# Transformer layer: gated linear attention, gMLP, feed-forward and gated per-layer embeddings

A Trainium2 kernel in raw Bass for eight cores, and a series of changes to it. Each change is traced through the code, then its result is given.

The kernel carries nine tiles of 128 tokens through projections, attention and spatial mixing, a feed-forward block, and a tail in which `gate`, `pe` and `mix` add a gated embedding to `h[t]`. Matmuls and, apart from those of `S.dmaT`, transposes run on the tensor engine into eight PSUM banks; the scalar and vector engines evacuate them, and the sync, scalar and GpSimd queues issue the DMAs. `Sched` appends every operation with the `Buf` objects it reads and writes; `flush` derives dependencies in append order, `_order` chooses an issue order, and `_emit` places semaphore waits. A writer waits for a buffer's last writer and all its readers, while a reader waits only for the last writer. In the tail, `pebank` rotates over six banks, and tiles from `ZT` up move their scaled result to an SBUF buffer from `zbuf`.

## The inputs

The reference program's inputs, by name, type and shape, before any split over the cores:

~~~text
x_prompt: float32 [4, 2048, 2048]
x_sample: float32 [128, 8, 2048]
state_gla: float32 [1, 128, 4, 128, 256]
p_prompt: float32 [1, 4, 2048, 256]
p_sample: float32 [1, 128, 8, 256]
g_mix: float32 [1, 2048]
w_in: float32 [1, 2048, 5136]
w_a2: float32 [1, 16, 512]
b_a: float32 [1, 512]
g_gla_norm: float32 [1, 4, 256]
g_gmlp_ln: float32 [1, 1024]
b_gmlp_ln: float32 [1, 1024]
w_s: float32 [1, 8, 128, 128]
b_s: float32 [1, 8, 128]
g_gmlp_out: float32 [1, 1024]
w_out: float32 [1, 2048, 2048]
g_ffn: float32 [1, 2048]
w_ffn_in: float32 [1, 2048, 11264]
w_ffn_out: float32 [1, 5632, 2048]
w_ple: float32 [1, 256, 2048]
g_ple: float32 [1, 2048]
g_ple_gate: float32 [1, 2048]
w_ple_gate: float32 [1, 2048, 2048]
g_final: float32 [2048]
~~~

## The kernel

This version passes the check below. Parts that the changes do not touch are left out, as marked.

~~~python
import numpy as np
import concourse.bass as bass
import concourse.mybir as mybir
from concourse.bass_utils import run_bass_kernel_spmd
from contextlib import ExitStack
import types
F32 = mybir.dt.float32
BF16 = mybir.dt.bfloat16
AF = mybir.ActivationFunctionType
ALU = mybir.AluOpType
AX = mybir.AxisListType
D = 2048
NPT = 8
NT = 9
NTOK = NT * 128
NPREV = 8
DFF = 5632
NFB = DFF // 512
EPS = 1e-6
T_V, T_R, T_U, T_VG = 0, 2, 4, 6
REORDER = True
SLACK = 0.5
TABLE = 1.3
VF = 3
SAMPLE_BOOST = 0.0
LAT = 0.3
DMA_RATE = 3.2e5
def _snap(fn, depth=0):
    if not isinstance(fn, types.FunctionType) or depth > 4:
        return fn
# ... lines 31 to 34 left out
    for c in cl:
# ... lines 36 to 42 left out
        cells.append(types.CellType(v))
    g = types.FunctionType(fn.__code__, fn.__globals__, fn.__name__, fn.__defaults__, tuple(cells))
    g.__kwdefaults__ = fn.__kwdefaults__
    return g
class Buf:
    __slots__ = ("name", "w", "r", "dsem", "dcnt", "dcls", "alias", "dead")
    def __init__(self, name):
        self.name = name
        self.w = {}
        self.r = {}
        self.dsem = None
        self.dcnt = 0
        self.dcls = None
        self.alias = None
        self.dead = False
class Op:
    __slots__ = ("kind", "e", "fn", "reads", "writes", "kb", "cost", "prev", "nb", "boost", "tab", "dl")
    def __init__(self, kind, e, fn, reads, writes, kb, cost, prev, nb, boost):
        self.boost = boost
        self.tab = None
        self.dl = None
        self.kind, self.e, self.fn, self.reads, self.writes = kind, e, fn, reads, writes
        self.kb, self.cost, self.prev, self.nb = kb, cost, prev, nb
class Sched:
    def __init__(self, nc, es):
        self.nc = nc
        self.es = es
        self.eng = {"pe": nc.tensor, "act": nc.scalar, "dve": nc.vector, "pool": nc.gpsimd, "sp": nc.sync}
        self.sem = {e: es.enter_context(nc.semaphore("sem_" + e)) for e in self.eng}
        self.cnt = {e: 0 for e in self.eng}
        self.waited = {e: {} for e in self.eng}
        self.dsems = []
        self.pend = []
        self.efree = {}
        self.nsem = 0
        self.nb = 0
        self.space = []
        self.bst = 0.0
        self.dl = None
    def buf(self, name, rng=None):
        b = Buf(name)
        if rng is not None:
            tid, lo, hi = rng
            b.alias = [o for (t2, l2, h2, o) in self.space if t2 != tid and l2 < hi and lo < h2]
            self.space.append((tid, lo, hi, b))
        return b
    def bufs(self, n, name, rngs=None):
        return [self.buf("%s%d" % (name, i), None if rngs is None else rngs[i]) for i in range(n)]
    def _touch(self, bl):
        prev = []
        for b in bl:
            if b.dead:
                raise RuntimeError("buffer %s is used after its memory was given away" % b.name)
            if b.alias:
                prev.extend(b.alias)
                for o in b.alias:
                    o.dead = True
                b.alias = None
        return prev
    def op(self, e, fn, reads=(), writes=(), cost=None, boost=0.0, tab=None):
        if cost is None:
            cost = {"pe": 0.6, "act": 0.6, "dve": 0.7, "pool": 1.2, "sp": 0.2}[e]
        prev = self._touch(list(reads) + list(writes))
        self.pend.append(Op("op", e, _snap(fn), list(reads), list(writes), None, float(cost), prev, 0, boost + self.bst))
        self.pend[-1].tab = tab
        self.pend[-1].dl = self.dl
    def dma(self, e, out, in_, reads=(), writes=(), key=None, after=(), boost=0.0):
        kb = key if key is not None else (writes[0] if writes else reads[0])
        nb = 4.0
        for s in in_.shape:
            nb *= s
        prev = self._touch(list(reads) + list(writes)) + [b for b in after]
        self.pend.append(Op("dma", e, (out, in_), list(reads), list(writes), kb, 2.6, prev, nb, boost + self.bst))
        self.pend[-1].dl = self.dl
    def dmaT(self, out, in_, reads=(), writes=()):
        nb = 2.0 * in_.shape[0] * in_.shape[1]
        prev = self._touch(list(reads) + list(writes))
        self.pend.append(Op("dma", "sp", (out, in_, True), list(reads), list(writes), writes[0], 4.0, prev, nb, self.bst))
        self.pend[-1].dl = self.dl
    def _wait(self, e, deps):
        w = self.waited[e]
        for sem, val in deps.items():
            if w.get(sem, 0) < val:
                self.eng[e].wait_ge(sem, val)
                w[sem] = val
    def _deps(self, o):
        deps = {}
        def add(d):
            for s, v in d.items():
                if deps.get(s, 0) < v:
                    deps[s] = v
        for b in o.reads:
            add(b.w)
        for b in o.writes:
            add(b.w)
            add(b.r)
        for b in o.prev:
            add(b.w)
            add(b.r)
        if o.e == "pe":
            deps.pop(self.sem["pe"], None)
        return deps
    def _commit(self, tok, reads, writes):
        s, v = tok
        for b in reads:
            if b.r.get(s, 0) < v:
                b.r[s] = v
        for b in writes:
            b.w = {s: v}
            b.r = {}
    def _emit(self, o):
        e = o.e
        if o.kind == "op":
            self._wait(e, self._deps(o))
            ins = o.fn()
            self.cnt[e] += 1
            ins.then_inc(self.sem[e], 1)
            self._commit((self.sem[e], self.cnt[e]), o.reads, o.writes)
            return
        kb = o.kb
        cls = "sw" if e == "pool" else "hw"
        if kb.dsem is not None and kb.dcls != cls:
            raise RuntimeError("buffer %s used as DMA key from both DGE kinds" % kb.name)
        if kb.dsem is None:
            self.nsem += 1
            kb.dsem = self.es.enter_context(self.nc.semaphore("ds%s%d" % (cls, self.nsem)))
            kb.dcls = cls
            self.dsems.append(kb)
        self._wait(e, self._deps(o))
        kb.dcnt += 16
        if len(o.fn) == 3:
            self.eng[e].dma_start(out=o.fn[0], in_=o.fn[1], transpose=True).then_inc(kb.dsem, 16)
        else:
            self.eng[e].dma_start(out=o.fn[0], in_=o.fn[1]).then_inc(kb.dsem, 16)
        self._commit((kb.dsem, kb.dcnt), o.reads, o.writes)
    def flush(self):
        ops = self.pend
        self.pend = []
        n = len(ops)
        if n == 0:
            return
        lastw, readers, lastkey = {}, {}, {}
        deps = [set() for _ in range(n)]
        for i, o in enumerate(ops):
            d = deps[i]
            for b in o.prev:
                if id(b) in lastw:
                    d.add(lastw[id(b)])
                d.update(readers.get(id(b), ()))
            for b in o.reads:
                if id(b) in lastw:
                    d.add(lastw[id(b)])
            for b in o.writes:
                if id(b) in lastw:
                    d.add(lastw[id(b)])
                d.update(readers.get(id(b), ()))
            if o.kb is not None:
                if id(o.kb) in lastkey:
                    d.add(lastkey[id(o.kb)])
                lastkey[id(o.kb)] = i
            for b in o.reads:
                readers.setdefault(id(b), []).append(i)
            for b in o.writes:
                lastw[id(b)] = i
                readers[id(b)] = []
            d.discard(i)
        order = list(range(n))
        if REORDER:
            order = self._order(ops, deps)
        for i in order:
            self._emit(ops[i])
    def _order(self, ops, deps):
        n = len(ops)
        users = [[] for _ in range(n)]
        ndep = [len(d) for d in deps]
        for i, d in enumerate(deps):
            for j in d:
                users[j].append(i)
        bl = [0.0] * n
        for i in range(n - 1, -1, -1):
            m = 0.0
            for u in users[i]:
                if bl[u] > m:
                    m = bl[u]
            own = ops[i].cost + (ops[i].nb / DMA_RATE if ops[i].kind == "dma" else 0.0)
            bl[i] = own + m + (LAT if users[i] else 0.0) + ops[i].boost
        efree = dict(self.efree)
        fin = [0.0] * n
        order = []
        slack = 0.0 if any(o.dl is not None for o in ops) else SLACK
        ready = {i: 0.0 for i in range(n) if ndep[i] == 0}
        while ready:
            bt = None
            cand = []
            for i, rt in ready.items():
# ... lines 238 to 240 left out
                u = t
                if ops[i].tab is not None and ops[i].tab != efree.get("table"):
                    t += TABLE
                cand.append((t, u, i))
                if bt is None or t < bt:
                    bt = t
            best = None
# ... lines 248 to 290 left out
    def finish(self):
        self.flush()
        deps = {self.sem[e]: self.cnt[e] for e in self.eng if self.cnt[e] > 0}
        for kb in self.dsems:
            deps[kb.dsem] = kb.dcnt
        for e in self.eng:
            self._wait(e, dict(deps))
class Region:
    tid = 0
    def __init__(self, t, lo, hi):
        self.t, self.lo, self.hi = t, lo // 4, hi // 4
        self.l, self.r = self.lo, self.hi
    def T(self, shape, dt, side="l"):
        p = shape[0]
        n = 1
        for s in shape[1:]:
            n *= s
        words = (n * (2 if dt == BF16 else 4) + 3) // 4
        words = (words + 7) // 8 * 8
        if side == "l":
            off = self.l
            self.l += words
        else:
            self.r -= words
            off = self.r
        assert self.l <= self.r, "region overflow: %d bytes over" % ((self.l - self.r) * 4)
        ap = self.t[0:p, off:off + words]
        if dt == BF16:
            ap = ap.bitcast(BF16)
        ap = ap[:, 0:n]
        if len(shape) == 3:
            ap = ap.rearrange("p (a b) -> p a b", a=shape[1])
        elif len(shape) == 4:
            ap = ap.rearrange("p (a b c) -> p a b c", a=shape[1], b=shape[2])
        Region.tid += 1
        return ap, (Region.tid, off * 4, (off + words) * 4)
    def mark(self):
        return (self.l, self.r)
    def release(self, m):
        self.l, self.r = m
def part(rng, off, n):
    return (rng[0], rng[1] + off, rng[1] + off + n)
def c_act(n, ptr=0):
    return 0.19 + 0.00083 * n + 0.09 * ptr
def c_dve(n, rate=1):
    return 0.15 + n / (960.0 * rate)
def c_pool(n):
    return 0.1 + 0.0024 * n
def c_mm(k, n):
    return k * max(0.06, n / 2400.0 + 0.0025)
TAB = {AF.Exp: "exp", AF.Ln: "exp", AF.Silu: "silu", AF.Gelu_apprx_tanh: "gelu", AF.Sigmoid: "sig"}
def build_nc():
    nc = bass.Bass("TRN2", target_bir_lowering=False)
    def din(name, shape):
        return nc.dram_tensor(name, list(shape), F32, kind="ExternalInput").ap()
    def dout(name, shape):
        return nc.dram_tensor(name, list(shape), F32, kind="ExternalOutput").ap()
# ... lines 348 to 371 left out
    w_pg = din("w_pg", [4, 4, 128, 2048])
    g_fin = din("g_fin", [D])
    y = dout("y", [NTOK, D])
    spo = dout("spo", [128, 4, 256])
    sso = dout("sso", [16, 128, 4, 256])
    vso = dout("vso", [128, 1024])
    with ExitStack() as es:
        S = Sched(nc, es)
        KB = 1024
        TOTAL = 207 * KB
        arena = nc.alloc_sbuf_tensor("arena", [128, TOTAL // 4], F32)
        RO = Region(arena, 0, 18 * KB)
        RM = Region(arena, 18 * KB, 36 * KB)
        RC = Region(arena, 0, 36 * KB)
        RA = Region(arena, 36 * KB, 72 * KB)
        RING = [Region(arena, (72 + 16 * i) * KB, (88 + 16 * i) * KB) for i in range(4)]
        MI = Region(arena, 136 * KB, TOTAL)
        pf = [es.enter_context(nc.psum_tensor("pf%d" % i, [128, 512], F32)) for i in range(6)]
        for i in range(6, 8):
            pf.append(es.enter_context(nc.psum_tensor("pf%d" % i, [128, 512], F32)))
        pb = [pf[i][:].bitcast(BF16) for i in range(6, 8)]
        Bpf = S.bufs(8, "pf")
        Bpb = Bpf[6:8]
        rr = {"pf": 0, "pb": 0}
        held = set()
        def nextpf():
            while True:
                i = rr["pf"]
                rr["pf"] = (i + 1) % 6
                if Bpf[i] not in held:
                    return pf[i], Bpf[i]
        def nextpb():
            i = rr["pb"]
            rr["pb"] = (i + 1) % 2
            return pb[i], Bpb[i]
        def run_streams(*gens):
            gl = [g for g in gens if g is not None]
            while gl:
                for g in list(gl):
                    try:
                        next(g)
                    except StopIteration:
                        gl.remove(g)
        def ACT(out, in_, func, reads, writes, n, ptr=0, **kw):
            S.op("act", lambda: nc.scalar.activation(out=out, in_=in_, func=func, **kw), reads=reads, writes=writes,
                 cost=c_act(n, ptr) + (0.17 if "accum_out" in kw else 0.0), tab=TAB.get(func))
        def ACOPY(out, in_, reads, writes, n):
            S.op("act", lambda: nc.scalar.copy(out=out, in_=in_), reads=reads, writes=writes, cost=c_act(n))
        def DCOPY(out, in_, reads, writes, n, rate=1):
            S.op("dve", lambda: nc.vector.tensor_copy(out=out, in_=in_), reads=reads, writes=writes, cost=c_dve(n, rate))
        def TT(out, a, b, op, reads, writes, n, rate=1):
            S.op("dve", lambda: nc.vector.tensor_tensor(out=out, in0=a, in1=b, op=op), reads=reads, writes=writes,
                 cost=c_dve(n, rate))
        def PTT(out, a, b, op, reads, writes, n):
            S.op("pool", lambda: nc.gpsimd.tensor_tensor(out=out, in0=a, in1=b, op=op), reads=reads, writes=writes,
                 cost=c_pool(n))
        def STT(out, a, s, b, op0, op1, reads, writes, n):
            S.op("dve", lambda: nc.vector.scalar_tensor_tensor(out=out, in0=a, scalar=s, in1=b, op0=op0, op1=op1),
                 reads=reads, writes=writes, cost=c_dve(n))
        def TS(out, a, s1, s2, op0, op1, reads, writes, n, rate=1):
            if s2 is None:
                S.op("dve", lambda: nc.vector.tensor_scalar(out=out, in0=a, scalar1=s1, scalar2=None, op0=op0),
                     reads=reads, writes=writes, cost=c_dve(n, rate))
            else:
                S.op("dve", lambda: nc.vector.tensor_scalar(out=out, in0=a, scalar1=s1, scalar2=s2, op0=op0, op1=op1),
                     reads=reads, writes=writes, cost=c_dve(n, rate))
        def RSTD(out, in_, reads, writes):
            S.op("act", lambda: nc.scalar.activation(out=out, in_=in_, func=AF.Sqrt, bias=EPS, scale=1.0), reads=reads, writes=writes,
                 cost=0.2, tab="sqrt")
            S.op("dve", lambda: nc.vector.reciprocal(out=out, in_=out), reads=writes, writes=writes, cost=0.17)
        def MM(jobs, reads, writes, cost):
            def f():
                for (o, l, r, st, sp_) in jobs:
                    ins = nc.tensor.matmul(o, lhsT=l, rhs=r, start=st, stop=sp_)
                return ins
            S.op("pe", f, reads=reads, writes=writes, cost=cost)
        def dense(out_ap, lhs, rhs, nk, reads, writes, n):
            MM([(out_ap, lhs(k), rhs(k), k == 0, k == nk - 1) for k in range(nk)], reads, writes, c_mm(nk, n))
        def TRN(jobs, reads, writes):
            def f():
                for (o, i) in jobs:
                    ins = nc.tensor.transpose(out=o, in_=i, identity=ident)
                return ins
            S.op("pe", f, reads=list(reads) + [Bid], writes=writes, cost=0.066 * len(jobs))
        ring_tile = []
        for i in range(4):
# ... lines 458 to 463 left out
        def ring_load(i, src, tag, after=()):
            t, lo, hi = ring_tile[i]
            Region.tid += 1
            b = S.buf("w_" + tag, (Region.tid, lo, hi))
            S.dma("pool", t.rearrange("p (q k) n -> p q (k n)", q=4), src.rearrange("q p n -> p q n"), writes=[b],
                  key=ring_key[i], after=after)
            return t, b
        def win(i, c, tag, after=()):
            return ring_load(i, w_tok[c], tag, after)
        def win_ch(i, src, tag, after=((), (), (), ())):
            lo = ring_tile[i][1]
            Region.tid += 1
            t4 = ring_tile[i][0].rearrange("p k n -> p (k n)").rearrange("p (c k n) -> p c k n", c=4, k=16)
            bs = S.bufs(4, "w_%s_" % tag, [(Region.tid, lo + 4096 * c, lo + 4096 * (c + 1)) for c in range(4)])
            for c in range(4):
                S.dma("pool", t4[:, c, :, :], src[c], writes=[bs[c]], key=chkey[i][c], after=after[c])
            return t4, bs
        def bcast(gt, Bg, vec):
            S.dma("sp", gt, vec.partition_broadcast(128), writes=[Bg])
# ... lines 483 to 491 left out
        BET = S.buf("ET", r_)
        def asel(ap, B, pattern, base, cm, op=ALU.is_ge, fill=0.0):
            S.op("pool", lambda: nc.gpsimd.affine_select(out=ap, in_=ap, pattern=pattern, compare_op=op, fill=fill,
                                                          base=base, channel_multiplier=cm), writes=[B], cost=0.5)
        def pset(ap, B, v):
            S.op("pool", lambda: nc.gpsimd.memset(ap, v), writes=[B], cost=0.3)
        def dset(ap, B, v, cost=0.2):
            S.op("dve", lambda: nc.vector.memset(ap, v), writes=[B], cost=cost)
# ... lines 500 to 559 left out
        def norm_p1(src, Bsrc, gain, Bg, xn, Bxn, ss, Bss):
            Bxn = list(Bxn)
            ACT(xn, src, AF.Square, Bsrc, Bxn + [Bss], D, scale=float(D) ** -0.5, accum_out=ss[:, 0:1])
            RSTD(ss[:, 1:2], ss[:, 0:1], [Bss], [Bss])
            STT(xn, src, ss[:, 1:2], gain, ALU.mult, ALU.mult, list(Bsrc) + [Bss, Bg], Bxn, D)
        def norm_p2(xn, Bxn, dst, Bdst, eng=("act", "dve")):
            Bxn = list(Bxn)
            for half in range(2):
                bank, Bb = nextpb()
                TRN([(bank[:, j * 128:(j + 1) * 128], xn[:, (half * 8 + j) * 128:(half * 8 + j + 1) * 128]) for j in range(8)],
                    [Bxn[half % len(Bxn)]], [Bb])
                src = bank[:].rearrange("p (k t) -> p k t", k=8)
                if eng[half] == "act":
                    ACOPY(dst(half), src, [Bb], [Bdst[half]], 1024)
                else:
                    DCOPY(dst(half), src, [Bb], [Bdst[half]], 1024, 2)
        def trans_to(jobs_src, Bsrc, dst, Bdst, eng, n):
            bank, Bb = nextpb()
            TRN([(bank[:, j * 128:(j + 1) * 128], s) for j, s in enumerate(jobs_src)], Bsrc, [Bb])
# ... lines 579 to 609 left out
        BUT = S.bufs(4, "UT", [part(r_, 1024 * i, 1024) for i in range(4)])
# ... lines 611 to 648 left out
        def xload(src, row, nbuf, boost=0.0):
            i = xcnt[0] % nbuf
            xcnt[0] += 1
            S.dma("sp", xs[i], src[row * 128:(row + 1) * 128, :], writes=[Bxs[i]], boost=boost)
            return xs[i], Bxs[i]
# ... lines 654 to 665 left out
        def scan(c, n, mask, Bm, dec=None):
            la, Bla = (dec or dec_p)[2:4]
            S.op("dve", lambda: nc.vector.tensor_tensor_scan(out=la[:, c, 0:n], data0=mask[:, 0:n], data1=la[:, c, 0:n],
                                                             initial=0.0, op0=ALU.mult, op1=ALU.add),
                 reads=[Bla[c], Bm], writes=[Bla[c]], cost=0.15 + 2 * n / 960.0)
        W = {}
# ... lines 672 to 686 left out
        def xnorm_p1(x_, Bx_, xn, Bxn, ss, Bss):
            Bxn = list(Bxn)
            ACT(xn, x_, AF.Square, [Bx_], Bxn + [Bss], D, scale=float(D) ** -0.5, accum_out=ss[:, 0:1])
            RSTD(ss[:, 1:2], ss[:, 0:1], [Bss], [Bss])
            STT(xn, x_, ss[:, 1:2], gmix, ALU.mult, ALU.mult, [Bx_, Bss] + Bgmix, Bxn, D)
        def prev_norm(n_):
            t = porder[n_]
            x_, Bx_ = px[n_]
            xnorm_p1(x_, Bx_, xnP[:, t, :], [BxnP[t]], sw[n_ % 4], Bsw[n_ % 4])
            norm_p2(xnP[:, t, :], [BxnP[t]], lambda hf: apT[:, psl(t), hf * 8:(hf + 1) * 8, :], BapT[t],
                    ("dve", "dve"))
# ... lines 698 to 742 left out
            def s_part(d):
                MM([(sb_[h // 2][0][:, (h % 2) * 256:(h % 2 + 1) * 256], UT[:, d % 4, h * 128:(h + 1) * 128],
                     Wv[h // 2][0][:, d, (h % 2) * 256:(h % 2 + 1) * 256], d == 0 and h % 2 == 0, d == 15 and h % 2 == 1)
                    for h in range(4)], [BUT[d % 4], Wv[0][1], Wv[1][1]], [sb_[0][1], sb_[1][1]], c_mm(4, 256))
# ... lines 747 to 766 left out
        def main_norm_gen():
            for n_, t in enumerate([8, 0, 1, 2, 3, 4, 5, 6, 7]):
                x_, Bx_ = xload(xm, t, 4)
                xn = aT[:, t, :, :].rearrange("p k j -> p (k j)")
                xnorm_p1(x_, Bx_, xn, BaT[t], sw[n_ % 4], Bsw[n_ % 4])
                norm_p2(xn, BaT[t], lambda hf: aT[:, t, hf * 8:(hf + 1) * 8, :], BaT[t], ("act", "dve"))
                yield
                yield
# ... lines 775 to 796 left out
        def kv_of(t):
            if t == 8:
                return kTs, qTs, 0, BkT[2], BqT[2], ktoks, [Bktoks], vtoks, Bvtoks
            return (kT, qT, t * 128, BkT[t // 4], BqT[t // 4], ktok[:, t, :], [Bktok[t // 2]], vtok[:, t, :], Bvtok[t])
# ... lines 801 to 856 left out
        def tok_proj(t, w):
            bank, Bb = nextpf()
            dense(bank[:], lambda k: aT[:, ph(t), k, :], lambda k: w[0][:, k, :], 16, [w[1]] + BaT[t], [Bb], 512)
            return bank, Bb
        def pair(shape, dt, name, nsub=None, side="r", reg=None, n=2):
            ts, Bs = [], []
            for i in range(n):
                t_, r_ = (reg or MI).T(shape, dt, side)
                ts.append(t_)
                Bs.append(S.buf("%s%d" % (name, i), r_) if nsub is None else S.bufs(nsub, "%s%d_" % (name, i), [r_] * nsub))
            return ts, Bs
        def v_tile(t):
            v_, Bv_ = kv_of(t)[7], kv_of(t)[8]
            for half in range(2):
                bank, Bb = tok_proj(t, Wv[half])
                ACOPY(v_[:, half * 512:(half + 1) * 512], bank[:], [Bb], [Bv_[half]], 512)
                yield
        def att(t, dst, Bdst):
            kx, qx, c0, Bk, Bq = kv_of(t)[0:5]
            ab, Bab = nextpf()
            M, BM = (blk, Bblk) if t == 8 else (tri, Btri)
            MM([(ab[:, h * 128:(h + 1) * 128], kx[:, h, c0:c0 + 128], qx[:, h, c0:c0 + 128], True, True) for h in range(4)],
               Bk + Bq, [Bab], 0.26)
            TT(dst, ab[:].rearrange("p (h t) -> p h t", h=4), M.unsqueeze(1).to_broadcast([128, 4, 128]), ALU.mult,
               [Bab, BM], [Bdst], 512)
# ... lines 882 to 1039 left out
        BWT = S.buf("WT", r_)
# ... lines 1041 to 1052 left out
        def spatial_weights():
            TT(WT, wsb, tri.unsqueeze(1).to_broadcast([128, 8, 128]), ALU.mult, [Bwsb, Btri] + Bgv[1], [BWT], 1024)
            for g in range(8):
                TT(Wblk[:, g, :].rearrange("p (j t) -> p j t", j=16), ws8[:, g, :].unsqueeze(1).to_broadcast([128, 16, 8]),
                   blk.rearrange("p (j t) -> p j t", j=16), ALU.mult, [Bws8, Bblk] + Bgv[1], [BWblk], 128)
        BcatM = S.bufs(NT, "catM")
        catM = gu.rearrange("p t (k j) -> p t k j", k=8)
        def stage_a(t):
            for half in range(2):
                bank, Bb = tok_proj(t, Wvg[half])
                ACT(gv[t][:, half * 512:(half + 1) * 512], bank[:], AF.Gelu_apprx_tanh, [Bb], [Bgv[t][half], Bst[t][half]],
                    512, accum_out=st[:, half, t:t + 1])
            ACT(vn[t % 2], gv[t], AF.Square, Bgv[t], [Bvn[t % 2], Bst[t][2]], 1024, scale=1.0 / 32, accum_out=st[:, 2, t:t + 1])
# ... lines 1066 to 1089 left out
        def u_proj(t):
            for half in range(2):
                bank, Bb = tok_proj(t, Wu[half])
                ACT(gu[:, t, half * 512:(half + 1) * 512], bank[:], AF.Gelu_apprx_tanh, [Bb], [Bgu[t][half]], 512)
# ... lines 1094 to 1108 left out
        def stage_d(t):
            mi = t % 2
            trans_to([mn[mi][:, j * 128:(j + 1) * 128] for j in range(8)], [Bmn[mi]], catM[:, t, :, :], [BcatM[t]] + Bgu[t], "act", 1024)
# ... lines 1112 to 1145 left out
        def cat(t, k):
            return catO[:, t, k, :] if k < 8 else catM[:, t, k - 8, :]
        def o_proj(t, db):
            bank, Bb = nextpf()
            dense(bank[:], lambda k: cat(t, k), lambda k: Wo[db][0][:, k, :], 16, [Wo[db][1], BcatO[t], BcatM[t]], [Bb], 512)
            hs = h[t][:, db * 512:(db + 1) * 512]
            TT(hs, bank[:], hs, ALU.add, [Bb, Bh[t][db]], [Bh[t][db]], 512)
# ... lines 1153 to 1180 left out
        def f_norm1(t):
            norm_p1(h[t], Bh[t], gffn, Bgffn, xf[t % 2], [Bxf[t % 2]], sf[t % 2], Bsf[t % 2])
        def f_norm2(t):
            norm_p2(xf[t % 2], [Bxf[t % 2]], lambda hf: (catO if hf == 0 else catM)[:, t, :, :], Bf[t])
# ... lines 1185 to 1191 left out
        def fTv(k, t0, t1):
            return (catO if k < 8 else catM)[:, t0:t1, k % 8, :]
# ... lines 1194 to 1209 left out
        def ffn1(fb):
            hi = fb % 2
            for uu in range(2):
                u = fb * 2 + uu
                slot, Bs = f1[u]
                for c in range(2):
                    j = uu * 2 + c
                    for gi, (t0, t1) in enumerate(groups):
                        n = (t1 - t0) * 128
                        rd = [b for t in range(t0, t1) for b in Bf[t]]
                        gb, Bgb = nextpf()
                        dense(gb[:, 0:n].rearrange("p (t j) -> p t j", j=128), lambda k: slot[:, 0, k, c * 128:(c + 1) * 128],
                              lambda k: fTv(k, t0, t1), 16, [Bs[0]] + rd, [Bgb], n)
                        ub, Bub = nextpf()
                        dense(ub[:, 0:n].rearrange("p (t j) -> p t j", j=128), lambda k: slot[:, 1, k, c * 128:(c + 1) * 128],
                              lambda k: fTv(k, t0, t1), 16, [Bs[1]] + rd, [Bub], n)
                        i = gcnt[0] % 2
                        gcnt[0] += 1
                        ACT(sg[i][:, 0:n], gb[:, 0:n], AF.Silu, [Bgb], [Bsg[i]], n)
                        TT(hT[hi][:, j, t0 * 128:t1 * 128], ub[:, 0:n], sg[i][:, 0:n], ALU.mult, [Bub, Bsg[i]], [BhT[hi][j][gi]], n)
                if u + 2 < 2 * NFB:
                    ld_f1(u + 2)
        def ffn2(fbs, t, sq=None):
            gi = t // 3
            for db in range(4):
                bk, Bbk = nextpf()
                jobs, rd = [], []
                for fb in fbs:
                    hi = fb % 2
                    rd += [f2[fb][1]] + [BhT[hi][j][gi] for j in range(4)]
                    for j in range(4):
                        jobs.append((bk[:], hT[hi][:, j, t * 128:(t + 1) * 128], f2[fb][0][:, j, db * 512:(db + 1) * 512],
                                     len(jobs) == 0, len(jobs) == 4 * len(fbs) - 1))
                MM(jobs, rd, [Bbk], c_mm(len(jobs), 512))
                hs = h[t][:, db * 512:(db + 1) * 512]
                TT(hs, bk[:], hs, ALU.add, [Bbk, Bh[t][db]], [Bh[t][db]], 512)
                if sq is not None:
                    ACT(bk[:], hs, AF.Square, [Bh[t][db]], [Bbk, sq[1]], 512, scale=float(D) ** -0.5, accum_out=sq[0][:, db:db + 1])
        ffn1(0)
        for fb in range(NFB - 2):
# ... lines 1250 to 1259 left out
        Wpg[1] = ([t_[:, 0:8, :], t_[:, 8:16, :]], [b_])
        pg3 = [c_[:, 5:9, :, :].rearrange("p t k j -> p (t k j)").rearrange("p (k n) -> p k n", k=8) for c_ in (catO, catM)]
        Bpg3 = S.bufs(2, "w_pg3_")
        for v in range(2):
            S.dma("pool", pg3[v].rearrange("p (q k) n -> p q (k n)", q=2), w_pg[3, 2 * v:2 * v + 2].rearrange("q p n -> p q n"),
                  writes=[Bpg3[v]] + [(BcatO, BcatM)[v][t] for t in range(5, 9)])
        Wpg[3] = (pg3, Bpg3)
# ... lines 1267 to 1269 left out
        Wpg[2] = ([t_[:, 0:8, :], t_[:, 8:16, :]], [b_])
        MI.l, MI.r = m_tail[0], MI.hi - 5 * 8 * KB // 4
        gpl, r_ = MI.T([128, D], F32)
        Bgpl = S.buf("gpl", r_)
        xg, Bxg = [None] * 2, [None] * 2
        xg[1], r_ = MI.T([128, D], BF16)
        Bxg[1] = S.buf("xg1", r_)
        RA.l = RA.lo + 4 * 8 * KB // 4
        xg[0], r_ = RA.T([128, D], BF16)
        Bxg[0] = S.buf("xg0", r_)
        gpg, r_ = MI.T([128, D], F32)
        Bgpg = S.buf("gpg", r_)
        bcast(gpg, Bgpg, g_pg)
        bcast(gpl, Bgpl, g_ple)
        gsl = lambda t: t if t < 5 else t - 5
        def g_norm1(t):
            s_, Bs_ = fss[:, t, :], Bfss[t]
            S.op("dve", lambda: nc.vector.reduce_sum(out=s_[:, 4:5], in_=s_[:, 0:4], axis=AX.X), reads=[Bs_], writes=[Bs_], cost=0.2)
            RSTD(s_[:, 5:6], s_[:, 4:5], [Bs_], [Bs_])
            STT(xg[t % 2], h[t], s_[:, 5:6], gpg, ALU.mult, ALU.mult, list(Bh[t]) + [Bs_, Bgpg], [Bxg[t % 2]], D)
        def g_norm2(t):
            if t < 2:
                norm_p2(xg[t % 2], [Bxg[t % 2]], lambda hf: (catO if hf == 0 else catM)[:, gsl(t), :, :], Bf[gsl(t)], ("act", "dve"))
            else:
                for hf in range(2):
                    S.dmaT((catO, catM)[hf][:, gsl(t), :, :], xg[t % 2][:, hf * 1024:(hf + 1) * 1024], [Bxg[t % 2]], [Bf[gsl(t)][hf]])
        def at(d, f, *a):
            S.dl = d
            f(*a)
            S.dl = None
        ZT = 4
        T0, TP = 31.2, 15.8
        for t in range(NT):
            at(3.5 * t, ffn2, [NFB - 1], t, (fss[:, t, :], Bfss[t]))
            if t < 5:
                at(3.5 * t + 5 if t == 0 else T0 + TP * (t - 1), g_norm1, t)
                at(3.5 * t + 6 if t == 0 else T0 + TP * (t - 1) + 1, g_norm2, t)
        wple, r_ = MI.T([128, 2, D], BF16, "r")
        Bwple = S.buf("wple", r_)
        S.dma("pool", wple, w_ple.rearrange("a p n -> p a n"), writes=[Bwple])
        junk, r_ = MI.T([128, 512], BF16, "r")
        Bjunk = S.buf("junk", r_)
        RING[0].release((RING[0].lo, RING[0].hi))
        sig, Bsig = pair([128, 512], F32, "sig", None, "l", RING[0], 4)
        gfin, r_ = RING[0].T([128, D], F32)
        Bgfin = S.buf("gfin", r_)
        bcast(gfin, Bgfin, g_fin)
        scn = [0]
        sigs = {}
        def gate(t, db):
            i = scn[0] % 4
            scn[0] += 1
            w, Bw = Wpg[db]
            gb, Bgb = pf[4 + scn[0] % 2], Bpf[4 + scn[0] % 2]
            dense(gb[:], lambda k: fTv(k, gsl(t), gsl(t) + 1), lambda k: w[k // 8][:, k % 8, :], 16, Bw + Bf[gsl(t)], [Bgb], 512)
            ACT(sig[i], gb[:], AF.Sigmoid, [Bgb], [Bsig[i]], 512)
            sigs[(t, db)] = i
        PEB = (0, 1, 2, 3, 6, 7)
        zb, Bzb = {}, {}
        def pebank(t, db):
            i = PEB[(4 * t + db) % 6]
            return pf[i][:], Bpf[i]
        def zbuf(t):
            if t not in zb and t - 2 in zb:
                zb[t], Bzb[t] = zb[t - 2], Bzb[t - 2]
            elif t not in zb:
                RA.l = RA.lo + (t - ZT) * 8 * KB // 4
                zb[t], r_ = RA.T([128, D], F32)
                Bzb[t] = S.bufs(4, "z%d_" % t, [part(r_, 2048 * q, 2048) for q in range(4)])
            return zb[t], Bzb[t]
        def pe(t):
            p_, Bp_ = pT[t % 2], BpT[t % 2]
            s_, Bs_ = pst[t % 2], Bpst[t % 2]
            S.dma("pool", p_, pmT[t], writes=[Bp_])
            for db in range(4):
                pk, Bpk = pebank(t, db)
                dense(pk, lambda k: p_[:, k, :], lambda k: wple[:, k, db * 512:(db + 1) * 512], 2, [Bp_, Bwple], [Bpk], 512)
                ACT(junk, pk, AF.Square, [Bpk], [Bjunk, Bs_], 512, scale=float(D) ** -0.5, accum_out=s_[:, db:db + 1])
            S.op("dve", lambda: nc.vector.reduce_sum(out=s_[:, 4:5], in_=s_[:, 0:4], axis=AX.X), reads=[Bs_], writes=[Bs_], cost=0.2)
            RSTD(s_[:, 5:6], s_[:, 4:5], [Bs_], [Bs_])
            for db in range(4):
                pk, Bpk = pebank(t, db)
                o_, Bo_ = pk, Bpk
                if t >= ZT:
                    z_, Bz_ = zbuf(t)
                    o_, Bo_ = z_[:, db * 512:(db + 1) * 512], Bz_[db]
                STT(o_, pk, s_[:, 5:6], gpl[:, db * 512:(db + 1) * 512], ALU.mult, ALU.mult, [Bpk, Bs_, Bgpl], [Bo_], 512)
        def mix(t, db):
            i = sigs[(t, db)]
            if t < ZT:
                pk, Bpk = pebank(t, db)
            else:
                pk, Bpk = zb[t][:, db * 512:(db + 1) * 512], Bzb[t][db]
            TT(sig[i], pk, sig[i], ALU.mult, [Bpk, Bsig[i]], [Bsig[i]], 512)
            hs = h[t][:, db * 512:(db + 1) * 512]
            TT(hs, hs, sig[i], ALU.add, [Bsig[i], Bh[t][db]], [Bh[t][db]], 512)
            ACT(sig[i], hs, AF.Square, [Bh[t][db]], [Bsig[i], Bfss[t]], 512, scale=float(D) ** -0.5, accum_out=fss[:, t, db:db + 1])
        def final1(t):
            S.op("dve", lambda: nc.vector.reduce_sum(out=fss[:, t, 4:5], in_=fss[:, t, 0:4], axis=AX.X), reads=[Bfss[t]],
                 writes=[Bfss[t]], cost=0.2)
            RSTD(fss[:, t, 5:6], fss[:, t, 4:5], [Bfss[t]], [Bfss[t]])
        def final2(t):
            for q in range(2):
                hs = h[t][:, q * 1024:(q + 1) * 1024]
                Bhh = Bh[t][2 * q:2 * q + 2]
                STT(hs, hs, fss[:, t, 5:6], gfin[:, q * 1024:(q + 1) * 1024], ALU.mult, ALU.mult, Bhh + [Bfss[t], Bgfin], Bhh, 1024)
                S.dma("sp", y[t * 128:(t + 1) * 128, q * 1024:(q + 1) * 1024], hs, reads=Bhh, key=Bhh[0])
        def last_gain(db):
            hs = h[NT - 1][:, db * 512:(db + 1) * 512]
            PTT(hs, hs, gfin[:, db * 512:(db + 1) * 512], ALU.mult, [Bh[NT - 1][db], Bgfin], [Bh[NT - 1][db]], 512)
        def last_out(db, eng):
            t = NT - 1
            hs = h[t][:, db * 512:(db + 1) * 512]
            B_ = [Bh[t][db]]
            if eng == "act":
                ACT(hs, hs, AF.Copy, B_ + [Bfss[t]], B_, 512, 1, scale=fss[:, t, 5:6])
            elif eng == "dve":
                TS(hs, hs, fss[:, t, 5:6], None, ALU.mult, None, B_ + [Bfss[t]], B_, 512, 2)
            else:
                STT(hs, hs, fss[:, t, 5:6], gfin[:, db * 512:(db + 1) * 512], ALU.mult, ALU.mult, B_ + [Bfss[t], Bgfin], B_, 512)
            S.dma("act" if eng == "act" else "sp", y[t * 128:(t + 1) * 128, db * 512:(db + 1) * 512], hs, reads=B_, key=B_[0])
        def to_sqrt(b):
            S.op("act", lambda: nc.scalar.activation(out=pst[0][:, 4:5], in_=pst[0][:, 4:5], func=AF.Sqrt, bias=EPS, scale=1.0),
                 reads=[Bpst[0], b], writes=[Bpst[0]], cost=0.2, tab="sqrt")
        order_ = (0, 1, 3, 2)
        for t in range(NT):
            b = T0 + TP * t
            at(b, gate, t, order_[0])
            if t == 0:
                for n_, db in enumerate(order_[1:]):
                    at(b + 3.5 * n_ + 3.5, gate, t, db)
            last = t == NT - 1
            if t < ZT:
                at(b + 1.5 if t else b + 12, pe, t)
            if t + 1 < NT and t >= ZT:
                at(b + 9.2, pe, t + 1)
            at(b + (4.5 if last else 9), mix, t, order_[0])
            for n_, db in enumerate(order_[1:]):
                if t > 0:
                    at(b + 3.5 * n_ + 3.5, gate, t, db)
                at(b + 3.5 * n_ + (8 if last else 10), mix, t, db)
                if last and n_ < 3:
                    at(b + 3.5 * n_ + 8.1, last_gain, order_[n_])
            if t == ZT - 1:
                at(b + 12.2, pe, t + 1)
            if last:
                at(b + TP - 1, to_sqrt, Bsig[sigs[(t, order_[3])]])
                at(b + TP + 4, final1, t)
                for db, eng in zip((order_[3], order_[0], order_[1], order_[2]), ("stt", "act", "dve", "act")):
                    at(b + TP + 5, last_out, db, eng)
            else:
                at(b + TP + 5.5, final1, t)
                at(b + TP + (22 if t < 7 else 7), final2, t)
            if t + 5 < NT:
                at(T0 + TP * (t + 4), g_norm1, t + 5)
                at(T0 + TP * (t + 4) + 1, g_norm2, t + 5)
        S.finish()
        print("[kernel] sems %d; engine op counts %s" % (S.nsem, S.cnt))
    return nc
_NC_CACHE = {}
def kernel(x_prompt, x_sample, state_gla, p_prompt, p_sample, g_mix, w_in, w_a2, b_a, g_gla_norm, g_gmlp_ln, b_gmlp_ln,
           w_s, b_s, g_gmlp_out, w_out, g_ffn, w_ffn_in, w_ffn_out, w_ple, g_ple, g_ple_gate, w_ple_gate, g_final):
    f = lambda a: np.ascontiguousarray(np.asarray(a, dtype=np.float32))
    x_prompt, x_sample, state_gla, p_prompt, p_sample = f(x_prompt), f(x_sample), f(state_gla), f(p_prompt), f(p_sample)
    wsT = np.ascontiguousarray(f(w_s).reshape(8, 128, 128).transpose(2, 0, 1))
    bsT = f(b_s).reshape(8, 128).T
    win = f(w_in).reshape(D, 5136)
    blocks = lambda w, n: np.ascontiguousarray(w.reshape(16, 128, -1, n).transpose(2, 1, 0, 3))
    quart = lambda w: np.ascontiguousarray(w.reshape(4, 4, 128, -1, 512).transpose(3, 0, 2, 1, 4)).reshape(-1, 4, 128, 2048)
    wa2b = np.zeros((128, 128), np.float32)
    for c in range(4):
# ... lines 1441 to 1443 left out
    shared = {
# ... lines 1445 to 1448 left out
        "b_ln": f(b_gmlp_ln).reshape(1024), "w_sT": wsT, "w_sTs": np.ascontiguousarray(np.tile(wsT[0:8, :, 0:8], (16, 1, 1))),
        "b_sT": np.ascontiguousarray(np.concatenate([bsT, np.tile(bsT[0:8], (16, 1))], axis=1)),
# ... lines 1451 to 1458 left out
    for c in range(8):
# ... lines 1460 to 1468 left out
        in_maps.append(m)
    if "nc" not in _NC_CACHE:
        _NC_CACHE["nc"] = build_nc()
    nc = _NC_CACHE["nc"]
    res = run_bass_kernel_spmd(nc, in_maps, core_ids=list(range(8)))
    r = res.results
    y_prompt = np.zeros((4, 2048, D), np.float32)
    y_sample = np.zeros((128, 8, D), np.float32)
    sp = np.zeros((1, 4, 4, 128, 256), np.float32)
    ss = np.zeros((1, 128, 4, 128, 256), np.float32)
    vs = np.zeros((1, 128, 8, 1024), np.float32)
    for c in range(8):
# ... lines 1481 to 1484 left out
        if half == 1:
            sp[0, b] = np.asarray(r[c]["spo"]).transpose(1, 0, 2)
        ss[0, 16 * c:16 * c + 16] = np.asarray(r[c]["sso"]).transpose(0, 2, 1, 3)
        vs[0, 16 * c:16 * c + 16] = np.asarray(r[c]["vso"]).reshape(16, 8, 1024)
    return (y_prompt, y_sample, sp, ss, vs)
~~~

## The check

Each version is built for the chip and then run in the instruction-level simulator with its race detector on. The run must end, and the outputs must be finite and agree with the reference within bounds. A version can fail by a data race (a PSUM bank conflict among them), a semaphore race, a deadlock, NaN or inf, wrong values, a read of memory that it has not written, or a refusal by the build. The simulator fills memory that was never written with NaN and refuses most reads of bytes that still belong to an earlier tile.

## Change 1, to the kernel above

~~~diff
--- before.py
+++ after.py
@@ -1288,11 +1288,7 @@
             RSTD(s_[:, 5:6], s_[:, 4:5], [Bs_], [Bs_])
             STT(xg[t % 2], h[t], s_[:, 5:6], gpg, ALU.mult, ALU.mult, list(Bh[t]) + [Bs_, Bgpg], [Bxg[t % 2]], D)
         def g_norm2(t):
-            if t < 2:
-                norm_p2(xg[t % 2], [Bxg[t % 2]], lambda hf: (catO if hf == 0 else catM)[:, gsl(t), :, :], Bf[gsl(t)], ("act", "dve"))
-            else:
-                for hf in range(2):
-                    S.dmaT((catO, catM)[hf][:, gsl(t), :, :], xg[t % 2][:, hf * 1024:(hf + 1) * 1024], [Bxg[t % 2]], [Bf[gsl(t)][hf]])
+            norm_p2(xg[t % 2], [Bxg[t % 2]], lambda hf: (catO if hf == 0 else catM)[:, gsl(t), :, :], Bf[gsl(t)], ("act", "dve"))
         def at(d, f, *a):
             S.dl = d
             f(*a)
~~~

This change makes `g_norm2` send every tile through `norm_p2`, with TensorE transposes and bank copies, instead of using `S.dmaT` for tiles from 2 up. Two things are to be checked: whether banks 6 and 7 hold no `pe` result still awaited by `mix` when `nextpb` hands them out, and whether `Bf[gsl(t)]` is rewritten only after every `gate` read of the tile stored there before.

`Bpb = Bpf[6:8]` makes the buffers from `nextpb` the same objects that `pebank` returns for banks 6 and 7. `g_norm2(0)` to `g_norm2(4)` are appended before any `pe`. `g_norm2(t + 5)` ends iteration `t`, for `t` from 0 to 3. By `PEB[(4 * t + db) % 6]`, the tiles using these banks up to there are 1, 2 and 4. All `mix` calls of tiles 1 and 2 precede the append of their iteration. `pe(4)` precedes `g_norm2(8)`, but its `STT` writes to `zb[4]`. So no awaited result lies in either bank. `TRN` lists the bank as a write and waits for the recorded reads, and the `dense` of `pe(5)` waits for the copies.

`gsl` sends tiles 5 to 8 to slots 0 to 3. The four `gate(t, db)` calls of iteration `t` list `Bf[gsl(t)]` as reads and are appended before `g_norm2(t + 5)`. The two copies write `Bdst[0]` on ACT and `Bdst[1]` on DVE, so `_deps` adds `b.r`, the PE count of those gates. Slot 4 is written once in this tail.

Verdict: it passes the check.

Result: the version passed the check.

## Change 2, to the kernel above

~~~diff
--- before.py
+++ after.py
@@ -1348,19 +1348,12 @@
             S.op("dve", lambda: nc.vector.reduce_sum(out=s_[:, 4:5], in_=s_[:, 0:4], axis=AX.X), reads=[Bs_], writes=[Bs_], cost=0.2)
             RSTD(s_[:, 5:6], s_[:, 4:5], [Bs_], [Bs_])
             for db in range(4):
-                pk, Bpk = pebank(t, db)
-                o_, Bo_ = pk, Bpk
-                if t >= ZT:
-                    z_, Bz_ = zbuf(t)
-                    o_, Bo_ = z_[:, db * 512:(db + 1) * 512], Bz_[db]
-                STT(o_, pk, s_[:, 5:6], gpl[:, db * 512:(db + 1) * 512], ALU.mult, ALU.mult, [Bpk, Bs_, Bgpl], [Bo_], 512)
+                pk, Bpk = pf[db], Bpf[db]
+                STT(pk[:], pk[:], s_[:, 5:6], gpl[:, db * 512:(db + 1) * 512], ALU.mult, ALU.mult, [Bpk, Bs_, Bgpl], [Bpk], 512)
         def mix(t, db):
             i = sigs[(t, db)]
-            if t < ZT:
-                pk, Bpk = pebank(t, db)
-            else:
-                pk, Bpk = zb[t][:, db * 512:(db + 1) * 512], Bzb[t][db]
-            TT(sig[i], pk, sig[i], ALU.mult, [Bpk, Bsig[i]], [Bsig[i]], 512)
+            pk, Bpk = pf[db], Bpf[db]
+            TT(sig[i], pk[:], sig[i], ALU.mult, [Bpk, Bsig[i]], [Bsig[i]], 512)
             hs = h[t][:, db * 512:(db + 1) * 512]
             TT(hs, hs, sig[i], ALU.add, [Bsig[i], Bh[t][db]], [Bh[t][db]], 512)
             ACT(sig[i], hs, AF.Square, [Bh[t][db]], [Bsig[i], Bfss[t]], 512, scale=float(D) ** -0.5, accum_out=fss[:, t, db:db + 1])
~~~

This change makes the scaling step of `pe` work in place on `pf[db]`, and `mix` read `pf[db]`, for every tile, without `pebank` or `zbuf` there. Two things are to be checked: whether `pf[db]` is the bank that `dense` filled through `pebank(t, db)` for every `t`, and whether the scaled result in `pf[db]` survives until `mix(t, db)` where `pe(t + 1)` is issued first.

`dense` and the `Square` pass still take `pebank(t, db)`, whose index starts at `4 * t % 6`: 0, 4, 2, 0, 4, 2, 0, 4, 2. Tile 1 is therefore filled into banks 6, 7, 0, 1. Its `STT` for `db` 0 now scales `pf[0]`, which holds quarter 2, by the gain of quarter 0, and `pf[2]` and `pf[3]` still hold tile 0's result. Tiles 2, 4, 5, 7 and 8 are mismatched likewise; `pf[db]` is the filled bank only for tiles 0, 3 and 6.

For `t` from `ZT` to 7 the loop appends `pe(t + 1)` before `mix(t, order_[0])`. In iteration 4, `pe(5)` fills banks 2, 3, 6, 7 and its `STT` multiplies `pf[0]` to `pf[3]` in place again. `mix(4, db)` then reads what tile 5 left, since nothing is kept in `zbuf`. Tile 6 loses its result to `pe(7)` in the same way.

Each in-place `STT` lists `Bpf[db]` as a write, so every access is ordered and the run ends without a race. The mismatch already spoils tile 1, before the second fault acts, and wrong numbers reach `y`.

Verdict: it gives wrong values.

Result: the version gave wrong values.

~~~text
output 0 (4, 2048, 2048): relative error 4.173e-01 (under 2e-2 is asked for); farthest at (3, 632, 1327): 2.637714147567749 for -1.5857582092285156
output 1 (128, 8, 2048): relative error 5.030e-01 (under 2e-2 is asked for); farthest at (112, 6, 551): -2.4734408855438232 for 1.1894092559814453
output 2 (1, 4, 4, 128, 256): relative error 4.381e-03 (under 2e-2 is asked for); farthest at (0, 0, 2, 119, 249): -1.3245089054107666 for -1.2392693758010864
output 3 (1, 128, 4, 128, 256): relative error 4.720e-03 (under 2e-2 is asked for); farthest at (0, 22, 1, 85, 171): -3.4129934310913086 for -3.531071186065674
output 4 (1, 128, 8, 1024): relative error 2.699e-03 (under 2e-2 is asked for); farthest at (0, 62, 4, 719): 1.5980935096740723 for 1.5757791996002197
~~~

## Change 3, to the kernel above

~~~diff
--- before.py
+++ after.py
@@ -1398,28 +1398,16 @@
             if t == 0:
                 for n_, db in enumerate(order_[1:]):
                     at(b + 3.5 * n_ + 3.5, gate, t, db)
-            last = t == NT - 1
-            if t < ZT:
-                at(b + 1.5 if t else b + 12, pe, t)
-            if t + 1 < NT and t >= ZT:
-                at(b + 9.2, pe, t + 1)
-            at(b + (4.5 if last else 9), mix, t, order_[0])
+            at(b + 4.5 if t else b + 12, pe, t)
+            at(b + 9, mix, t, order_[0])
             for n_, db in enumerate(order_[1:]):
                 if t > 0:
                     at(b + 3.5 * n_ + 3.5, gate, t, db)
-                at(b + 3.5 * n_ + (8 if last else 10), mix, t, db)
-                if last and n_ < 3:
-                    at(b + 3.5 * n_ + 8.1, last_gain, order_[n_])
-            if t == ZT - 1:
-                at(b + 12.2, pe, t + 1)
-            if last:
+                at(b + 3.5 * n_ + 10, mix, t, db)
+            if t == NT - 1:
                 at(b + TP - 1, to_sqrt, Bsig[sigs[(t, order_[3])]])
-                at(b + TP + 4, final1, t)
-                for db, eng in zip((order_[3], order_[0], order_[1], order_[2]), ("stt", "act", "dve", "act")):
-                    at(b + TP + 5, last_out, db, eng)
-            else:
-                at(b + TP + 5.5, final1, t)
-                at(b + TP + (22 if t < 7 else 7), final2, t)
+            at(b + TP + 5.5 if t < 8 else b + TP + 8, final1, t)
+            at(b + TP + 22 if t < 8 else b + TP + 9, final2, t)
             if t + 5 < NT:
                 at(T0 + TP * (t + 4), g_norm1, t + 5)
                 at(T0 + TP * (t + 4) + 1, g_norm2, t + 5)
~~~

This change issues `pe(t)` inside iteration `t` for every tile and finishes the last tile through `final1` and `final2` instead of `last_gain` and `last_out`. Two things are to be checked: whether each `mix(t, db)` finds tile `t`'s scaled result in its `pebank` bank or `zb[t]`, and whether `h[8]` is scaled by `gfin` exactly once and stored completely.

In iteration `t` the append order is `gate(t, order_[0])`, `pe(t)`, then the `mix` calls with the other gates between them; for `t` 0 all four gates come before `pe(0)`. Gates write `pf[4]` or `pf[5]`, outside `PEB`, and `g_norm2` closes the iteration with DMA transposes or, in the earlier loop, precedes every `pe`. For `t < ZT` nothing appended between the `STT` and `mix(t, db)` writes that bank. For later tiles the `STT` writes `zb[t]`; `zb[6]` shares `zb[4]`, but `pe(6)` follows all of `mix(4, db)`. Each `dense` that reuses a bank waits for its recorded readers, so every `mix` finds its own tile.

`last_gain` and `last_out` are still defined, but no call remains. `final1(8)` follows the four `mix(8, db)` calls and reads their four sums in `Bfss[8]`; `final2(8)` follows it. Its two `STT` calls each cover 1024 of 2048 columns and multiply by `gfin` once, under `Bh[8][0:2]` and `Bh[8][2:4]`. Each store reads the same buffers, so it waits for its `STT`, and `finish` waits for both keys' full counts.

Verdict: it passes the check.

Result: the version passed the check.

## Change 4, to the kernel above

~~~diff
--- before.py
+++ after.py
@@ -1401,7 +1401,7 @@
             last = t == NT - 1
             if t < ZT:
                 at(b + 1.5 if t else b + 12, pe, t)
-            if t + 1 < NT and t >= ZT:
+            if t + 1 < NT and t >= ZT - 1:
                 at(b + 9.2, pe, t + 1)
             at(b + (4.5 if last else 9), mix, t, order_[0])
             for n_, db in enumerate(order_[1:]):
@@ -1410,8 +1410,6 @@
                 at(b + 3.5 * n_ + (8 if last else 10), mix, t, db)
                 if last and n_ < 3:
                     at(b + 3.5 * n_ + 8.1, last_gain, order_[n_])
-            if t == ZT - 1:
-                at(b + 12.2, pe, t + 1)
             if last:
                 at(b + TP - 1, to_sqrt, Bsig[sigs[(t, order_[3])]])
                 at(b + TP + 4, final1, t)
~~~

This change issues `pe(4)` in iteration 3 before that iteration's `mix` calls, through the widened `ZT - 1` condition, rather than after them. Two things are to be checked: whether `pe(4)` is still issued exactly once and before `mix(4, db)`, and whether the banks `pebank(4, db)` selects are disjoint from those `mix(3, db)` has yet to read.

`t + 1 < NT and t >= ZT - 1` holds for `t` from 3 to 7, and the separate `t == ZT - 1` call is gone. `pe(4)` is appended once, in iteration 3, ahead of every `mix(4, db)`. That place holds.

`pebank(3, db)` gives banks 0, 1, 2, 3 and `pebank(4, db)` gives 6, 7, 0, 1. When `pe(4)` is appended, `mix(3, 0)` and `mix(3, 1)` have not yet been. The `dense` of tile 4 for `db` 2 becomes the last writer of `Bpf[0]`. Besides the `STT` of `pe(4)`, two readers follow it: the ACT `Square` into `junk`, and the DVE multiply of `mix(3, 0)` into `sig[0]`.

`_deps` adds only `b.w` for a read, so both wait for PE and neither waits for the other. The multiply needs only `Bpf[0]` and `Bsig[0]`; the `Square` also writes `Bjunk`, which no DVE operation uses, and `Bpst[0]`, whose last DVE users belong to `pe(2)`. The Trainium skill (PSUM — Partial Sum Buffer) states that two engines on one bank and quadrant collide, reads included. The two reads of `pf[0]` race; `mix(3, 0)` would also consume tile 4's product.

Verdict: it fails with a data race.

Result: the version failed with a data race.

~~~text
PsumBankConflict: PSUM bank conflict (core 0): Activation READ(pf0) and the earlier DVE READ(pf0) both use PSUM bank 0, partitions 0-31, and nothing orders them: the earlier instruction is DVE instruction #1129 and engine Activation is only synchronized with DVE instructions through #1124. Two engines may not access one 2048-byte PSUM bank within the same 32-partition quadrant at the same time, reads included and whether or not their bytes overlap (here partitions 0-127 on DVE and 0-127 on Activation): the bank is one single-ported RAM per partition and the hardware does not arbitrate. On trn2 the NEFF runs to completion and NRT reports TRAINIUM_NC_ERROR_TYPE_PSUM_COLLISION (NRT_EXEC_COMPLETED_WITH_ERR, code 1004), a colliding read can return corrupted data and a colliding Activation or DVE write is mostly dropped; measured for every pairing of a PE write, an Activation read or write and a DVE read or write in one block, clean across quadrants and across banks. Order the two with a semaphore wait, or put them on different banks. (neuron-cc's scheduler fences such pairs, in a pass concourse does not run; Tile serializes the accesses to each PSUM bank.)
[cut]
~~~

## Change 5, to the kernel above

~~~diff
--- before.py
+++ after.py
@@ -1342,9 +1342,9 @@
             s_, Bs_ = pst[t % 2], Bpst[t % 2]
             S.dma("pool", p_, pmT[t], writes=[Bp_])
             for db in range(4):
-                pk, Bpk = pebank(t, db)
-                dense(pk, lambda k: p_[:, k, :], lambda k: wple[:, k, db * 512:(db + 1) * 512], 2, [Bp_, Bwple], [Bpk], 512)
-                ACT(junk, pk, AF.Square, [Bpk], [Bjunk, Bs_], 512, scale=float(D) ** -0.5, accum_out=s_[:, db:db + 1])
+                pk, Bpk = pf[db], Bpf[db]
+                dense(pk[:], lambda k: p_[:, k, :], lambda k: wple[:, k, db * 512:(db + 1) * 512], 2, [Bp_, Bwple], [Bpk], 512)
+                ACT(junk, pk[:], AF.Square, [Bpk], [Bjunk, Bs_], 512, scale=float(D) ** -0.5, accum_out=s_[:, db:db + 1])
             S.op("dve", lambda: nc.vector.reduce_sum(out=s_[:, 4:5], in_=s_[:, 0:4], axis=AX.X), reads=[Bs_], writes=[Bs_], cost=0.2)
             RSTD(s_[:, 5:6], s_[:, 4:5], [Bs_], [Bs_])
             for db in range(4):
~~~

This change makes the matmuls and the sum-of-squares pass in `pe` use `pf[db]`, while the later scaling step and `mix` keep their `pebank` and `zbuf` operands. Two things are to be checked: whether `pebank(t, db)` names the bank that `dense` has just filled for every `t`, and whether writing `pf[db]` leaves intact any earlier tile's result still awaiting its `mix`.

`dense` and the `Square` pass now use `pf[0]` to `pf[3]` for every tile, while the scaling loop takes `pebank(t, db)`. Its index starts at `4 * t % 6`, so the two agree for tiles 0, 3 and 6 only. Tile 1 is filled into banks 0 to 3 but scaled in 6, 7, 0, 1. For `db` 0 the `STT` multiplies `pf[6]`, which holds bf16 transposes from `norm_p2`; for `db` 2 it multiplies `pf[0]`, the product of quarter 0, by the gain of quarter 2. `mix(1, db)` reads those banks. Tiles 4, 5, 7 and 8 copy equally foreign quarters into their `zb` buffers.

For `t < ZT`, `pe(t)` follows all of `mix(t - 1, db)`, and `pe(4)` follows all of `mix(3, db)`. From tile 4 the awaited result lies in SBUF. Writing `pf[db]` therefore destroys nothing still awaited, and the second place holds.

The `STT` waits through `Bs_` for all four `Square` reads, so ACT and DVE stay ordered on each bank. The run ends without a race, and wrong embedding terms are added to `h[t]`.

Verdict: it gives wrong values.

Result: the version gave wrong values.

~~~text
output 0 (4, 2048, 2048): relative error 3.987e-01 (under 2e-2 is asked for); farthest at (0, 224, 1266): 2.3975343704223633 for -2.0888051986694336
output 1 (128, 8, 2048): relative error 5.043e-01 (under 2e-2 is asked for); farthest at (51, 6, 1664): -4.425518035888672 for -0.6314112544059753
output 2 (1, 4, 4, 128, 256): relative error 4.381e-03 (under 2e-2 is asked for); farthest at (0, 0, 2, 119, 249): -1.3245089054107666 for -1.2392693758010864
output 3 (1, 128, 4, 128, 256): relative error 4.720e-03 (under 2e-2 is asked for); farthest at (0, 22, 1, 85, 171): -3.4129934310913086 for -3.531071186065674
output 4 (1, 128, 8, 1024): relative error 2.699e-03 (under 2e-2 is asked for); farthest at (0, 62, 4, 719): 1.5980935096740723 for 1.5757791996002197
~~~
